# A change to a kernel

A Trainium2 kernel in raw Bass. Each change is traced through the code before it is run; then its result is given, and at the end why.

## The inputs

From the reference program:

~~~python
D_MODEL = 2048
BATCH = 1
SEQ = 256
DEPTH = 1
DEC_BATCH = 8
DEC_SEQ = 4
PAST_LEN = 256
PAGE_SIZE = 128
GDN_HEADS = 8
GDN_DK = 128
GDN_DV = 128
GDN_CONV = 4
GDN_CHUNK = 64
GDN_QK_W = GDN_HEADS * GDN_DK
GDN_V_W = GDN_HEADS * GDN_DV
DSA_HEADS = 8
DSA_KV_HEADS = 2
DSA_HEAD_DIM = 128
IDX_HEADS = 8
IDX_DIM = 64
IDX_SCALE = IDX_HEADS ** -0.5 * IDX_DIM ** -0.5
DSA_TOPK = 256
Q_BLOCK = 128
ROPE_THETA = 500000.0
ROPE_FRACTION = 4
D_FF = 5632
FFN_CONV = 3
NORM_EPS = 1e-6
kernel_name = "hybrid_gdn_dsa_convffn_decode_step"
~~~

The reference program's inputs, by name, type and shape:

~~~text
x_prompt: float32 [1, 256, 2048]
x_sample: float32 [8, 4, 2048]
c_prompt: float32 [1, 2048]
c_sample: float32 [8, 2048]
cache_k: float32 [1, 20, 128, 2, 128]
cache_v: float32 [1, 20, 128, 2, 128]
cache_idx_k: float32 [1, 20, 128, 64]
page_table: int32 [8, 2]
state_gdn: float32 [1, 8, 8, 128, 128]
state_gdn_conv: float32 [1, 8, 3, 3072]
state_ffn_conv: float32 [1, 8, 2, 11264]
w_ada: float32 [1, 2048, 12288]
b_ada: float32 [1, 12288]
g_norm1: float32 [1, 2048]
w_in: float32 [1, 2048, 10328]
w_gdn_conv: float32 [1, 4, 3072]
a_log: float32 [1, 8]
dt_bias: float32 [1, 8]
g_gdn_norm: float32 [1, 128]
w_gdn_out: float32 [1, 1024, 2048]
w_dsa_out: float32 [1, 1024, 2048]
w_o: float32 [1, 2048, 2048]
g_norm2: float32 [1, 2048]
w_up: float32 [1, 2048, 11264]
w_ffn_conv: float32 [1, 3, 11264]
b_ffn_conv: float32 [1, 11264]
w_down: float32 [1, 5632, 2048]
g_final: float32 [2048]
~~~

## The kernel

This version passes the check below. Parts that the changes do not touch are left out, as marked.

~~~python
from contextlib import ExitStack
import numpy as np
import concourse.bass as bass
from concourse import mybir
P = 128
D_MODEL, SEQ, DB, TS = 2048, 256, 8, 4
PAGE, PAST, NPOOL = 128, 256, 20
H, DK, CONV = 8, 128, 4
QH, KV, HD = 8, 2, 128
IH, ID = 8, 64
D_FF, FCONV = 5632, 3
ROPE_THETA, EPS = 500000.0, 1e-6
NS = DB * TS
N = SEQ + NS
NC = 1 + DB
NCP = NC + NC % 2
KT = D_MODEL // P
KS, CT = 4, 2
SLOT = KS * CT * P
RAW, RAW_I, RAW_M, RAW_A = 8, 6, 5, 4
RING, RING_I, RING_A = 4, 3, 2
# ... lines 22 to 25 left out
HB = 4
# ... lines 27 to 33 left out
V_BADA = 0
V_G1 = V_BADA + 6 * KT
V_G2 = V_G1 + KT
V_GF = V_G2 + KT
# ... lines 38 to 41 left out
V_ALL = V_GN + 1
# ... lines 43 to 127 left out
def ffn_slots():
    per, up_of = 4 * (KT // KS) + KT // CT, (0, KT // KS, 2 * (KT // KS) + KT // CT, 3 * (KT // KS) + KT // CT)
    out = []
    for first, count in SUPERS:
# ... lines 132 to 196 left out
def decoder_step(nc, A, O):
    f32, f32r, i32 = mybir.dt.float32, mybir.dt.float32r, mybir.dt.int32
    ALU, ACT, AX = mybir.AluOpType, mybir.ActivationFunctionType, mybir.AxisListType
    ds = bass.ds
    ctx = ExitStack()
    with ctx:
# ... lines 203 to 228 left out
        causal_s, sel, eps_c, one_c = cv["causal_s"], cv["sel"], cv["eps"], cv["one"]
        vec = fixed.take("vec", [P, V_ALL])
        ada = fixed.take("ada", [P, 6 * KT, NC])
# ... lines 232 to 236 left out
        h_hi = fixed.take("h_hi", [P, KT, N], f32r)
        h_lo = fixed.take("h_lo", [P, KT, N], f32r)
# ... lines 239 to 320 left out
        hs = Place(ht_at).take("hs", [P, KT, NS])
        np_.at += 4 * HB * N
        hf = np_.take("hf", [P, HB, SEQ])
        amul = np_.take("amul", [P, KT, NC])
# ... lines 325 to 372 left out
        rsq_s = sm.take("rsq_s", [P, 1])
# ... lines 374 to 389 left out
        assert fp.at <= rows_at
        fh = Place(np_.at)
        hcx = fh.take("hcx", [P, 2 * FT, NS])
        htmp = Place(ht_at).take("htmp", [P, 2 * FT, DB])
# ... lines 394 to 399 stand in the diff
        raw_free = [sem(f"raw_free{i}") for i in range(RAW)]
        hi_ready = sem("hi_ready")
        lo_ready, lo_dve = sem("lo_ready"), sem("lo_dve")
        ring_free = sem("ring_free")
# ... lines 404 to 410 left out
        sq_ready, sq_used, ssq_ready, rs_ready = sem("sq_ready"), sem("sq_used"), sem("ssq_ready"), sem("rs_ready")
        xr_ready, sq_sum = sem("xr_ready"), sem("sq_sum")
        x_in2 = sem("x_in2")
        h_t, h_hi_ready, h_lo_ready = sem("h_t"), sem("h_hi_ready"), sem("h_lo_ready")
        hs_t, hs_hi, hs_lo = sem("hs_t"), sem("hs_hi"), sem("hs_lo")
# ... lines 416 to 431 left out
        x_done = sem("x_done")
# ... lines 433 to 435 left out
        y_ready = sem("y_ready")
        used = [0] * 4
        gbase = {}
        for name, groups, sets in (("ada1", KT // CT, 2), ("in", N_IN, 2), ("go", KT // CT, 4), ("wo", KT // CT, 3),
                                   ("up0", 16, 2), ("dn0", 8, 2), ("up1", 16, 2), ("dn1", 8, 2), ("up2", 12, 2), ("dn2", 8, 2)):
# ... lines 441 to 443 left out
        def grp(name, sets, g, i=0, per=0):
            return g % sets, gbase[name][g % sets] + g // sets + i * (per // sets)
        stretches, uses = [], [0] * RAW
        for first, end, size in ((0, BASE["in"], RAW), (BASE["in"], BASE["ada2"], RAW_I), (BASE["mix"], BASE["go"], RAW_M), (BASE["go"], NSLOTS, RAW)):
# ... lines 448 to 450 left out
        def raw_at(name, j, i=0, per=0):
            s_ = BASE[name] + j
            first, _, size, before = next(t for t in stretches if t[0] <= s_ < t[1])
            return (s_ - first) % size, before[(s_ - first) % size] + (s_ - first) // size + i * (per // size)
        def wait_group(eng, name, g, i=0, per=0):
            if name == "go":
                j, per_j = 2 * g + 1, 2 * per
            elif name[:2] == "dn":
                k = SUPERS[int(name[2])][1]
                j, per_j = k * g + k - 1, k * per
            else:
                j, per_j = 4 * g + 3, 4 * per
# ... lines 463 to 484 left out
        def _(sp):
            def load(r, use, slot):
                sp.wait_ge(raw_free[r], use + 1)
                sp.dma_start(raw[r].rearrange("p k c -> p (k c)"),
                             A["stream"][ds(slot, 1), :, :].rearrange("s p n -> (s p) n")).then_inc(raw_in[r], 16)
            def load_one(r, use, at):
                sp.wait_ge(raw_free[r], use + 1)
                sp.dma_start(raw[r].rearrange("p k c -> p (k c)"), A["stream"][at, :, :]).then_inc(raw_in[r], 16)
# ... lines 493 to 495 left out
            def gather_ik(k):
                b, g, pid = page_of(k)
                u = ID * (b % 2)
                sp.dma_start(ik_c[u:u + ID, b // 2, PAGE * g:PAGE * (g + 1)],
                              A["cik"][ds(pid, 1), :, :].rearrange("s p n -> (s p) n")).then_inc(X["ikl"], 16)
            def gather_kv(k):
                b, g, pid = page_of(k)
                sp.dma_start(kt_c[:, b, :, PAGE * g:PAGE * (g + 1)],
                              A["ck"][ds(pid, 1), :, :].rearrange("s p (k n) -> (s p) k n", k=KV)).then_inc(X["kvl"], 16)
                sp.dma_start(v_c[:, b, g, :],
                              A["cv"][ds(pid, 1), :, :].rearrange("s p n -> (s p) n")).then_inc(X["kvl"], 16)
            for n, (first, end, size, before) in enumerate(stretches):
                if n == 0:
                    for j in range(BASE["in"]):
                        r, use = raw_at("ada1", j)
                        load_one(r, use, ada_slot(j))
                        if j in (9, 13):
                            k0, done = (0, x_in) if j == 9 else (KT // 2, x_in2)
                            sp.dma_start(x[:, k0:k0 + KT // 2, :].rearrange("p k n -> p (k n)"),
                                         A["x"][:, k0 * N:(k0 + KT // 2) * N]).then_inc(done, 16)
                    continue
                if n == 1:
                    for j in range(4 * N_IN):
                        r, use = raw_at("in", j)
                        load_one(r, use, in_slot(j))
                        if j == RAW_I - 1:
                            sp.dma_start(consts[:, CONST_1:], A["consts"][:, CONST_1:]).then_inc(const_in, 16)
                        if j == RAW_I:
                            sp.wait_ge(X["load"], 16)
# ... lines 525 to 535 left out
                if n == 3:
                    for j in range(BASE["ffn"] - BASE["go"]):
                        r, use = raw_at("go", j)
                        if j == RAW_M:
                            sp.wait_ge(G["pe"], g_pe(NPAIR - 1, "s2"))
                        load_one(r, use, go_slot(j) if j < 2 * (KT // CT) else BASE["go"] + j)
                    continue
                loops = (end - first) // size
                with sp.Fori(0, loops) as i:
                    for r in range(size):
                        load(r, i + before[r], i * size + (first + r))
                for r in range(end - first - loops * size):
                    load(r, before[r] + loops, first + loops * size + r)
# ... lines 549 to 557 stand in the diff
            for m in range(2):
                sp.wait_ge(sout[m], 16 * H // 2)
        @block.gpsimd
        def _(pool):
            for r in range(RAW):
                pool.sem_inc(raw_free[r], 1)
            pool.sem_inc(ring_free, RING)
            pool.sem_inc(sq_used, 2)
            pool.sem_inc(h_lo_ready, HB)
            def lo(name, j, i=0, per=0):
                r, _ = raw_at(name, j, i, per)
# ... lines 569 to 578 stand in the diff
                        lo(name, first + j, i, per)
            pool.wait_ge(c_ready, 1)
            nc.gpsimd.tensor_tensor(cact[:, :, 1, :], c_f[:, :, :], cact[:, :, 0, :].bitcast(f32), ALU.subtract).then_inc(c_ready, 1)
            for j in range(4 * N_IN):
                lo("in", j)
            for j in range(NFILL):
# ... lines 585 to 594 stand in the diff
        def _(act):
            A_ = nc.scalar.activation
            act.sem_inc(conv_used, 2)
            for g_ in range(4):
                act.sem_inc(grp_free[g_], 1)
            act.dma_start(c_f[:, :, :].rearrange("p k n -> p (k n)"), A["c"]).then_inc(c_in, 16)
            act.dma_start(consts[:, 0:CONST_1], A["consts"][:, 0:CONST_1]).then_inc(const_in, 16)
            act.dma_start(vec[:, :], A["vec"]).then_inc(const_in, 16)
            act.dma_start(heads_v[:, :], A["heads_v"]).then_inc(const_in, 16)
            act.dma_start(ptab[:, :], A["ptab"]).then_inc(X["load"], 16)
            def hi(name, j, i=0, per=0):
                r, use = raw_at(name, j, i, per)
                q, cnt = split_at(name, j, i, per)
                act.wait_ge(raw_in[r], use * 16 + 16)
                act.wait_ge(ring_free, cnt + (2 if name == "go" and j in (1, 2) else 1) + {"in": RING - RING_I, "mix": RING - RING_I}.get(name, 0))
                A_(w_hi[q], raw[r], ACT.Copy).then_inc(hi_ready, 1)
# ... lines 611 to 613 left out
            A_(cact[:, :, 0, :], c_f[:, :, :], ACT.Copy).then_inc(c_ready, 1)
            def squares_of(n, i, s_, tile_done=None, before=0):
                if tile_done is not None:
                    act.wait_ge(tile_done, i * 2 + (before + s_ + 1))
                act.wait_ge(sq_used, i * 2 + (n - 1) * KT + s_ + 1)
                A_(sq[:, s_, :], x[:, ds(i * 2 + s_, 1), :].rearrange("p k n -> p (k n)"),
                   ACT.Square).then_inc(sq_ready, 1)
            def rms(n):
                act.wait_ge(ssq_ready, n + 1)
                A_(bank[7][:, 0:N], bank[7][:, 0:N], ACT.Ln, bias=eps_c, scale=1.0 / D_MODEL)
                act.drain()
                A_(bank[7][:, 0:N], bank[7][:, 0:N], ACT.Exp, scale=-0.5).then_inc(rs_ready, 1)
# ... lines 626 to 628 left out
            def round_pair(m):
                act.wait_ge(h_t, m + 1)
                act.wait_ge(xr_ready, m // 2 + 1)
                act.wait_ge(h_lo_ready, 2 * m + 2)
                for k in (2 * m, 2 * m + 1):
                    A_(h_hi[:, k, 0:SEQ], x[:, k, 0:SEQ], ACT.Identity, scale=amul[:, k, 0:1], bias=ada[:, k, 0:1])
                    last = A_(hf[:, k % HB, :], x[:, k, 0:SEQ], ACT.Identity, scale=amul[:, k, 0:1], bias=ada[:, k, 0:1])
                last.then_inc(h_hi_ready, 2)
# ... lines 637 to 651 stand in the diff
                        hi("ada1", 4 * n + s_)
                    if s_ == 1 and SQUARE_AT <= n < SQUARE_AT + 4:
                        square_quad(n - SQUARE_AT)
                if n == RMS_AT:
                    act.wait_ge(const_in, 48)
# ... lines 657 to 661 left out
            for j in range(RING_I):
                hi("in", j)
# ... lines 664 to 735 left out
            def rows_a():
# ... lines 737 to 745 left out
                A_(sm_a[:, :], sm_a[:, :], ACT.Ln, bias=one_c[0:H, :]).then_inc(row_act, 1)
# ... lines 747 to 757 left out
            def probs(u):
                act.wait_ge(X["m"], u + 1)
                if u < KV:
                    A_(s_s[:, :], s_s[:, :], ACT.Exp, bias=stat[:, 0, 2:3], scale=sc_, accum_out=stat[:, 1, 2:3]).then_inc(X["p"], 1)
                else:
                    A_(s_p[:, 0:P], s_p[:, 0:P], ACT.Exp, bias=stat[:, 0, 0:1], scale=sc_, accum_out=stat[:, 1, 0:1])
                    A_(s_p[:, P:], s_p[:, P:], ACT.Exp, bias=stat[:, 0, 1:2], scale=sc_, accum_out=stat[:, 1, 1:2]).then_inc(X["p"], 1)
            def probs_t(u):
                act.wait_ge(X["pt"], u + 1)
                A_(p_t[:, :, :].rearrange("p c n -> p (c n)"), bank[5][:, 0:3 * P], ACT.Copy).then_inc(X["pts"], 1)
# ... lines 768 to 770 left out
            for n in range(1, N_IN + 1):
# ... lines 772 to 786 left out
                if n == 2:
                    act.wait_ge(X["iwt"], 1)
                    A_(iw_t[:, :, :].rearrange("p c n -> p (c n)"), bank[6][:, 0:2 * IH], ACT.Copy, scale=IDX_SCALE)
                    A_(iwc[:, :], bank[6][:, 2 * IH:2 * IH + 2], ACT.Copy, scale=IDX_SCALE).then_inc(X["iwd"], 1)
# ... lines 791 to 798 left out
                if n == 5:
# ... lines 800 to 802 left out
                    A_(vtok_s[0:NS, :], bank[5][0:NS, 0:KV * HD], ACT.Copy).then_inc(X["vtd"], 1)
# ... lines 804 to 852 left out
            def pair_round(u):
                act.wait_ge(G["og"], u + 1)
                A_(og[:, 2 * u:2 * u + 2, 0:SEQ], z[:, 2 * u:2 * u + 2, 0:SEQ], ACT.Copy).then_inc(G["oh"], 1)
            def pair_act(u, k):
# ... lines 857 to 859 left out
                if k in range(2, 2 + 2 * LV, 2):
# ... lines 861 to 864 left out
                    A_(x_p[:, :, :].rearrange("p c n -> p (c n)"), bank[3][:, :], ACT.Copy).then_inc(G["xs"], 1)
                if k in (16, 19):
                    m = (k - 16) // 3
                    act.wait_ge(G["pe"], g_pe(u, f"u{m}"))
                    A_(u_t[:, :, :].rearrange("p h n -> p (h n)"), bank[6][:, 2 * m * P:2 * (m + 1) * P], ACT.Copy).then_inc(G["us"], 1)
# ... lines 870 to 875 left out
            def quad_act(s, k):
# ... lines 877 to 882 left out
                if k in (2, 4):
                    act.wait_ge(Q["pe"], q_pe(s, f"x{k // 2 - 1}"))
                    A_(x_s[:, :], bank[7][:, 2 * P:3 * P], ACT.Copy).then_inc(Q["xs"], 1)
# ... lines 886 to 897 left out
                if k == 11:
                    act.wait_ge(Q["pe"], q_pe(s, "u"))
                    A_(u_s[:, :], bank[7][:, 0:P], ACT.Copy).then_inc(Q["us"], 1)
                if k == 13:
# ... lines 902 to 906 left out
                    A_(rsq_s[:, :], rsq_s[:, :], ACT.Exp, scale=-0.5).then_inc(Q["rs"], 1)
# ... lines 908 to 927 left out
            for p in range(NPOS):
# ... lines 929 to 932 left out
                if quad_at(p - 1) and quad_at(p - 1)[1] == QST - 1:
                    s = quad_at(p - 1)[0]
                    act.wait_ge(Q["og"], s + 1)
                    A_(og[:, 4 * s:4 * s + 4, SEQ:], z[:, 4 * s:4 * s + 4, SEQ:], ACT.Copy).then_inc(Q["oh"], 1)
# ... lines 937 to 946 left out
            LA = 4
            act.wait_ge(G["pe"], g_pe(NPAIR - 1, "s2"))
            for j in range(LA):
                hi("go", j)
            act.wait_ge(hist_z, 1)
            act.dma_start(hcx[:, :, 0:HI_F], A["ffn_hist"].rearrange("p (t n) -> p t n", t=2 * FT)).then_inc(hist_in, 16)
            for m in range(KT // CT):
                bs, _ = grp("go", 4, m)
                hi("go", LA + 2 * m)
                hi("go", LA + 2 * m + 1)
                act.wait_ge(mix_part, m + 1)
                for c in range(CT):
                    last = A_(mix[:, CT * m + c, :], bank[2 * bs + c][:, 0:N], ACT.Copy)
                last.then_inc(mix_cast, 1)
                if m % 4 == 3:
                    k0 = m // 4 * (KT // 2)
                    act.dma_start(x[:, k0:k0 + KT // 2, :].rearrange("p k n -> p (k n)"),
# ... lines 964 to 979 stand in the diff
                wait_group(act, name, g, i, per)
                for c in range(CT):
                    A_(y[:, c, 0:SEQ], bank[2 * bs + c][:, 0:SEQ], AC, scale=vec[:, ds(t + (c + V_WF + (FCONV - 1) * 2 * FT), 1)])
                for c in range(CT):
                    A_(fpt[:, ds(t + c, 1), :].rearrange("p k n -> p (k n)"), bank[2 * bs + c][:, SEQ - FCONV + 1:SEQ], AC)
                    last = A_(ftl[:, ds(t + c, 1), :].rearrange("p k n -> p (k n)"), bank[2 * bs + c][:, N - HI_F:N], AC)
                last.then_inc(tap_done, 1)
            def silu_pair(p, t):
                act.wait_ge(y_done, p + 1)
                act.wait_ge(act_done, p + 1)
                for c in range(CT):
                    last = A_(bank[4 + c][:, 0:N], y_g[:, c, :], ACT.Silu, bias=vec[:, ds(t + (c + V_BF), 1)])
# ... lines 992 to 999 left out
            for n, (first, count) in enumerate(SUPERS):
                up = f"up{n}"
                with act.Fori(0, count) as i:
                    for half in range(2):
# ... lines 1004 to 1007 left out
                        hi(up, j + 1, i, 16)
                        silu_pair(p, t)
                        hi(up, j + 2, i, 16)
                        hi(up, j + 3, i, 16)
                        taps(up, g + 1, y_v, t + FT, i, 4)
                        hi(up, j + 4, i, 16)
                        hi(up, j + 5, i, 16)
                        act_round(p, i * FC + CT * half)
                        hi(up, j + 6, i, 16)
                        hi(up, j + 7, i, 16)
                if n < len(SUPERS) - 1:
                    with act.Fori(0, count) as i:
                        for j in range(8, 16):
                            hi(f"dn{n}", j, i, 8)
            act.wait_ge(tap_done, 4 * NCH)
            act.dma_start(O["ffn_tail_s"], ftl[:, :, :].rearrange("p t n -> p (t n)")).then_inc(out_done, 16)
            act.dma_start(O["ffn_tail_p"], fpt[:, :, :].rearrange("p t n -> p (t n)")).then_inc(out_done, 16)
            k = SUPERS[-1][1]
# ... lines 1026 to 1031 stand in the diff
            rms(2)
        @block.vector
        def _(dve):
            V = nc.vector
            T_, S_, STT, CP = V.tensor_tensor, V.tensor_scalar, V.scalar_tensor_tensor, V.tensor_copy
            row = lambda a: a.rearrange("p k n -> p (k n)")
            def ada_rest(j):
# ... lines 1039 to 1041 left out
                T_(rest[r], raw[r], w_hi[q].bitcast(f32), ALU.subtract).then_inc(lo_dve, 1)
# ... lines 1043 to 1046 left out
            def cond_bias(m):
# ... lines 1048 to 1050 left out
                T_(halves(ada), bank[2 * (m % 2) + 1][:, 0:CT * 2 * NCP].rearrange("p (c q n) -> p q c n", c=CT, q=2)[:, :, :, 0:NC],
                   vec[:, V_BADA:V_BADA + 2 * KT].rearrange("p (q k) -> p q k", q=2)[:, :, k:k + CT].unsqueeze(3).to_broadcast([P, 2, CT, NC]),
                   ALU.add).then_inc(grp_free[m % 2], 1)
                dve.drain()
                STT(amul[:, k:k + CT, :], ada[:, KT + k:KT + k + CT, :], 1.0, vec[:, V_G1 + k:V_G1 + k + CT].unsqueeze(2).to_broadcast([P, CT, NC]),
                    ALU.add, ALU.mult).then_inc(h_t, 1)
            def add_squares(q):
# ... lines 1058 to 1061 left out
                T_(sq1[:, t, :], sq1[:, t, :], sq1[:, t + 1, :], ALU.add).then_inc(sq_sum, 1)
            def scale_x(q):
                xq = x[:, 4 * q:4 * q + 4, :]
                T_(xq, xq, bank[7][:, 0:N].unsqueeze(1).to_broadcast([P, 4, N]), ALU.mult).then_inc(xr_ready, 1)
            def lo_pair(m):
                k = 2 * m
                dve.wait_ge(h_hi_ready, k + 2)
                T_(h_lo[:, k:k + 2, 0:SEQ], hf[:, k % HB:k % HB + 2, :], h_hi[:, k:k + 2, 0:SEQ].bitcast(f32),
                   ALU.subtract).then_inc(h_lo_ready, 2)
            tb4 = lambda a: a.rearrange("p k (t b) -> p k t b", b=DB)
            of_b = lambda a: a.unsqueeze(2).to_broadcast([P, 4, TS, DB])
            def samples(b):
# ... lines 1074 to 1077 left out
                T_(tb4(hs[:, k, :]), tb4(hs[:, k, :]), of_b(ada[:, k, 1:NC]), ALU.add).then_inc(hs_t, 1)
            def lo_samples(b):
                k = slice(4 * b, 4 * b + 4)
                dve.wait_ge(hs_hi, b + 1)
                T_(h_lo[:, k, SEQ:], hs[:, k, :], h_hi[:, k, SEQ:].bitcast(f32), ALU.subtract).then_inc(hs_lo, 1)
# ... lines 1083 to 1085 left out
            for n in range(2 * KT // CT):
                for s_ in range(4):
# ... lines 1088 to 1101 left out
                    if s_ == 3 and XR_AT <= n < XR_AT + 4:
                        if n == XR_AT:
                            dve.wait_ge(rs_ready, 1)
                        scale_x(n - XR_AT)
                if n in SAMPLE_AT:
                    samples(SAMPLE_AT[n])
            cond_copy(2 * KT // CT - 1)
            lo_pair(KT // CT - 2)
            cond_bias(KT // CT - 1)
            samples(3)
# ... lines 1112 to 1136 stand in the diff
                bs, _ = grp("in", 2, n)
                tiles, kind = turned_tiles(m)
                dve.wait_ge(X["raw"], m + 1)
                for t_, c in tiles:
                    T_(t_, bank[2 * bs + c][:, 0:N], rope[:, 2 * kind, :], ALU.mult)
# ... lines 1142 to 1147 left out
            def sin_part(n):
                m = TURNED.index(n)
                tiles, kind = turned_tiles(m)
                dve.wait_ge(X["rot"], m + 1)
                for t_, c in tiles:
# ... lines 1153 to 1158 left out
            def rows_part():
# ... lines 1160 to 1178 left out
                T_(rows[:, 3, SEQ:].rearrange("p (t b) -> p t b", b=DB), rows[:, 0, SEQ:].rearrange("p (t b) -> p t b", b=DB),
                   rows[:, 0, N - DB:N].unsqueeze(1).to_broadcast([H, TS, DB]), ALU.subtract).then_inc(row_dve, 1)
# ... lines 1181 to 1201 left out
            sets = [(sc_p[:, 0:P], wk_p[:, 0:P], top8[:, 0, :]), (sc_p[:, P:], wk_p[:, P:], top8[:, 1, :]),
# ... lines 1203 to 1470 left out
            def rest_of(j):
# ... lines 1472 to 1474 left out
                T_(rest[r], raw[r], w_hi[q].bitcast(f32), ALU.subtract).then_inc(lo_dve, 1)
# ... lines 1476 to 1481 left out
            def mix_bias(g):
# ... lines 1483 to 1485 left out
                T_(qc(ada[:, t:t + CT * TB, :]),
                   bank[7][:, TURN_COL:TURN_COL + CT * TB * NCP].rearrange("p (c q n) -> p q c n", c=CT, q=TB)[:, :, :, 0:NC],
                   qc(vec[:, V_BADA + t:V_BADA + t + CT * TB].unsqueeze(2).to_broadcast([P, CT * TB, NC])), ALU.add).then_inc(ada_free, 1)
# ... lines 1489 to 1509 left out
            def pair_lo(u):
                dve.wait_ge(G["oh"], u + 1)
                T_(og[:, H + 2 * u:H + 2 * u + 2, 0:SEQ], z[:, 2 * u:2 * u + 2, 0:SEQ],
                   og[:, 2 * u:2 * u + 2, 0:SEQ].bitcast(f32), ALU.subtract).then_inc(G["ol"], 1)
            ch4 = lambda a: a.rearrange("p (c n) -> p c n", c=4)
            def level_mask(l):
                T_(bt[:, l % 2, :, :], ch4(bank[6][:, :]), lev[:, l, :].unsqueeze(1).to_broadcast([P, 4, P]), ALU.mult).then_inc(G["bt"], 1)
            def pair_dve(u, k):
# ... lines 1518 to 1560 left out
                if k == 18:
                    dve.wait_ge(G["pe"], g_pe(u, "ks"))
# ... lines 1563 to 1584 left out
            def quad_dve(s, k):
                col = lambda m: bank[7][:, m * P:(m + 1) * P]
                if k == 0:
                    dve.wait_ge(Q["pe"], q_pe(s, "kt"))
                    STT(e_s[:, :], col(0), t_q(T_GC, s), cv["neg_s"], ALU.subtract, ALU.min).then_inc(Q["e"], 1)
# ... lines 1590 to 1597 left out
                    T_(bt_s[:, :, :], col(1).unsqueeze(1).to_broadcast([P, 2, P]), lev_s, ALU.mult).then_inc(Q["bt"], 1)
# ... lines 1599 to 1601 left out
                if k == 3:
                    dve.wait_ge(Q["pe"], q_pe(s, "dt0"))
                    tv = tt_s[:, :, :].rearrange("p m n -> p (m n)")
                    T_(tv, tv, bank[7][:, 0:2 * P], ALU.subtract).then_inc(Q["t"], 1)
                if k == 5:
                    dve.wait_ge(Q["pe"], q_pe(s, "dt1"))
                    T_(tt_s[:, 0, :], tt_s[:, 0, :], col(0), ALU.subtract).then_inc(Q["t"], 1)
# ... lines 1609 to 1611 left out
                if k == 10:
                    dve.wait_ge(Q["pe"], q_pe(s, "kt2"))
                    S_(o_s[:, :], col(3), t_q(T_E, s), None, ALU.mult)
                    STT(r_s[:, :], col(2), t_q(T_NE, s), nv_s[:, :], ALU.mult, ALU.add).then_inc(Q["r"], 1)
                if k == 12:
                    dve.wait_ge(Q["pe"], q_pe(s, "oc"))
                    T_(o_s[:, :], o_s[:, :], col(1), ALU.add).then_inc(Q["o"], 1)
                if k == 14:
                    dve.wait_ge(Q["rs"], s + 1)
                    S_(o_s[:, :], o_s[:, :], rsq_s[:, :], t_q(T_C, s), ALU.mult, ALU.mult).then_inc(Q["on"], 1)
# ... lines 1622 to 1631 left out
                if k == 21:
                    dve.wait_ge(Q["pe"], q_pe(s, "ot"))
                    zs = z[:, 4 * s:4 * s + 4, SEQ:]
                    STT(zs, col(0).rearrange("p (h n) -> p h n", h=4), vec[:, V_GN:V_GN + 1], zs, ALU.mult, ALU.mult).then_inc(Q["og"], 1)
# ... lines 1636 to 1639 left out
            for p in range(NPOS):
# ... lines 1641 to 1644 left out
                if quad_at(p - 1) and quad_at(p - 1)[1] == QST - 1:
                    s = quad_at(p - 1)[0]
                    dve.wait_ge(Q["oh"], s + 1)
                    T_(og[:, H + 4 * s:H + 4 * s + 4, SEQ:], z[:, 4 * s:4 * s + 4, SEQ:],
                       og[:, 4 * s:4 * s + 4, SEQ:].bitcast(f32), ALU.subtract).then_inc(Q["ol"], 1)
# ... lines 1650 to 1684 left out
            def residual(bs, t, gate_tile):
                tb = lambda a: a.rearrange("p (t b) -> p t b", b=DB)
                for c in range(CT):
                    xt, gt = row(x[:, ds(t + c, 1), :]), row(ada[:, ds(gate_tile + (t + c), 1), :])
                    STT(xt[:, 0:SEQ], bank[2 * bs + c][:, 0:SEQ], gt[:, 0:1], xt[:, 0:SEQ], ALU.mult, ALU.add)
                for c in range(CT):
                    gt, ps = row(ada[:, ds(gate_tile + (t + c), 1), :]), bank[2 * bs + c][:, SEQ:N]
                    T_(tb(ps), tb(ps), gt[:, 1:NC].unsqueeze(1).to_broadcast([P, TS, DB]), ALU.mult)
                dve.drain()
                for c in range(CT):
                    xt = row(x[:, ds(t + c, 1), :])
                    T_(xt[:, SEQ:], xt[:, SEQ:], bank[2 * bs + c][:, SEQ:N], ALU.add)
                dve.drain()
            dve.wait_ge(hist_in, 16)
            h_old, h_new = hcx[:, :, 0:DB], hcx[:, :, DB:HI_F]
            wf = lambda w_: vec[:, V_WF + w_ * 2 * FT:V_WF + (w_ + 1) * 2 * FT].unsqueeze(2).to_broadcast([P, 2 * FT, DB])
            T_(htmp[:, :, :], h_new, wf(1), ALU.mult)
            T_(h_old, h_old, wf(0), ALU.mult)
# ... lines 1703 to 1708 stand in the diff
                if g % (KT // CT // 2) == 0:
                    dve.wait_ge(x_back[g // (KT // CT // 2)], 16)
                residual(bs, 2 * g, 2 * KT)
                dve.sem_inc(grp_free[bs], 1)
                dve.sem_inc(x_done, 2)
# ... lines 1714 to 1720 stand in the diff
                ps = lambda c: bank[2 * bs + c]
                w_of = lambda c, w_: vec[:, ds(t + (c + V_WF + w_ * 2 * FT), 1)]
                wait_group(dve, name, g, i, per)
                dve.wait_ge(tap_done, n_tap)
                for c in range(CT):
                    STT(y[:, c, SEQ:], ps(c)[:, SEQ:N], w_of(c, 2), row(hcx[:, ds(t + c, 1), :]), ALU.mult, ALU.add)
                for c in range(CT):
                    STT(y[:, c, 1:SEQ], ps(c)[:, 0:SEQ - 1], w_of(c, 1), y[:, c, 1:SEQ], ALU.mult, ALU.add)
                dve.drain()
                for c in range(CT):
                    STT(y[:, c, SEQ + DB:], ps(c)[:, SEQ:N - DB], w_of(c, 1), y[:, c, SEQ + DB:], ALU.mult, ALU.add)
                for c in range(CT):
                    STT(y[:, c, 2:SEQ], ps(c)[:, 0:SEQ - 2], w_of(c, 0), y[:, c, 2:SEQ], ALU.mult, ALU.add)
# ... lines 1734 to 1738 left out
            def up_pair(name, half, first, i):
# ... lines 1740 to 1752 left out
                for c in range(CT):
                    T_(row(act_lo[:, ds(at + c, 1), :]), bank[6 + c][:, 0:N], row(act_hi[:, ds(at + c, 1), :]).bitcast(f32), ALU.subtract)
                dve.drain()
                dve.sem_inc(act_ready, 1)
            for n, (first, count) in enumerate(SUPERS):
                with dve.Fori(0, count) as i:
                    for half in range(2):
                        up_pair(f"up{n}", half, first, i)
                for m in range(KT // CT):
                    bs, _ = grp(f"dn{n}", 2, m)
                    wait_group(dve, f"dn{n}", m)
                    residual(bs, 2 * m, 5 * KT)
# ... lines 1765 to 1777 stand in the diff
            row = lambda a: a.rearrange("p k n -> p (k n)")
            def tr(out, in_, n):
                return nc.tensor.transpose(out, in_, ident[0:n, 0:n])
            def wait_rest(name, j, i, per):
                _, cnt = split_at(name, j, i, per)
# ... lines 1783 to 1790 left out
            def cond_slot(name, out, j, s_, i=0, per=0):
                r, _ = raw_at(name, j, i, per)
# ... lines 1793 to 1797 left out
                wait_rest(name, j, i, per)
# ... lines 1799 to 1815 left out
            def turn(m):
                bs, cnt = grp("ada1", 2, m)
                pe.wait_ge(cond_cp, 2 * m + 4)
                pe.wait_ge(grp_free[bs], cnt + 1)
                for c in range(CT):
# ... lines 1821 to 1831 stand in the diff
                        ins = MM(banks[c][:, 0:N], w_, lo_of(k), start=False, stop=False)
                wait_rest(name, j, i, per)
                for k in range(KS):
                    for c in range(CT):
                        ins = MM(banks[c][:, 0:N], rest[r][:, k, c * P:(c + 1) * P], hi_of(k),
                                 start=False, stop=(last_ and k == KS - 1))
# ... lines 1838 to 1859 stand in the diff
                MM(bank[7][:, 0:N], ones, sq[:, s_ % 2, :], start=(s_ == 0), stop=(s_ == KT - 1)).then_inc(sq_used, 1)
            def norm_end(n):
                pe.wait_ge(sq_used, n * KT + 2)
                pe.sem_inc(ssq_ready, 1)
# ... lines 1864 to 1881 left out
            def rotate(n):
                m = TURNED.index(n)
                tiles, kind = turned_tiles(m)
# ... lines 1885 to 1995 left out
            def token_sums(part):
                m, t = 1 - part // 2, H * (part // 2)
                pe.wait_ge(G["sq"], part // 2 + 1)
# ... lines 1999 to 2037 left out
            for n in range(N_IN):
                bs, cnt = grp("in", 2, n)
                banks = (bank[2 * bs], bank[2 * bs + 1])
                pe.wait_ge(grp_free[bs], cnt + 1)
                for s_ in range(KT // KS):
                    if n == 0:
                        pe.wait_ge(hs_lo, s_ + 1)
                        pe.wait_ge(h_lo_ready, HB + (s_ + 1) * KS)
                        pe.wait_ge(h_hi_ready, (s_ + 1) * KS)
# ... lines 2047 to 2098 left out
            def pair_pe(u, k):
                part = lambda t, ch: qkv[:, t + 2 * u + ch // 2, (ch % 2) * P:(ch % 2 + 1) * P]
# ... lines 2101 to 2264 left out
            ah, al = (lambda k: act_hi[:, k, :]), (lambda k: act_lo[:, k, :])
            for n, (first, count) in enumerate(SUPERS):
                up, dn = f"up{n}", f"dn{n}"
                if n == 0:
                    for g in range(4):
                        group(up, 2, g, 4 * g, 4, hh, hl, norm=None if g else 1)
                peel = 1 if n == 0 else 0
                with pe.Fori(0, count - peel) as i:
                    for g in range(4):
                        group(up, 2, g + 4 * peel, 4 * g + 16 * peel, 4, hh, hl, i, 4, 16)
                if n < len(SUPERS) - 1:
                    with pe.Fori(0, KT // CT // 2) as i:
                        for m in range(2):
# ... lines 2278 to 2288 stand in the diff
    k, c = w.shape
    a = w.reshape(k // (KS * P), KS, P, c // (CT * P), CT * P)
    return a.transpose(3, 0, 2, 1, 4).reshape(c // (CT * P), k // (KS * P), P, SLOT)
def feature_major(a):
# ... lines 2293 to 2296 left out
def kernel(**inputs):
    import concourse.bacc as bacc
    from concourse.bass_utils import run_bass_kernel_spmd
    I = {k: np.asarray(v) for k, v in inputs.items()}
# ... lines 2301 to 2316 left out
    up, dn = slots_of(I["w_up"][0], None), slots_of(I["w_down"][0], None)
# ... lines 2318 to 2366 left out
    kp, ks = split(tokens(o["k"], KV))
# ... lines 2368 to 2379 left out
~~~

## The check

Each version is built for the chip and then run in the instruction-level simulator with its race detector on. The run must end, and the outputs must be finite and agree with the reference within bounds. A version can fail by a data race, a semaphore race, a deadlock, NaN or inf, wrong values, a read of memory that it has not written, or a refusal by the build. The simulator fills memory that was never written with NaN and refuses most reads of bytes that still belong to an earlier tile.

## Change 1, to the kernel above

~~~diff
--- before.py
+++ after.py
@@ -394,6 +394,7 @@
         for q_ in (pl, gq, tp, fh):
             assert q_.at <= nc.sbuf_usable_end, (q_.at, nc.sbuf_usable_end)
         bank = [ctx.enter_context(nc.psum_tensor(f"bank{i}", [P, 512], f32)) for i in range(8)]
+        hs_p = bank[2][:, :].rearrange("p (k n) -> p k n", k=KT)
         def sem(name):
             return ctx.enter_context(nc.semaphore(name))
         raw_in = [sem(f"raw_in{i}") for i in range(RAW)]
@@ -549,9 +550,8 @@
             for j, at in enumerate(ffn_slots()):
                 r, use = raw_at("ffn", j)
                 load_one(r, use, at)
-            for part in range(4):
-                k0, k1 = part * KT // 4, (part + 1) * KT // 4
-                sp.wait_ge(y_ready, k1 // 2)
+            for part, (k0, k1) in enumerate(((0, 5), (5, 10), (10, 14), (14, KT))):
+                sp.wait_ge(y_ready, k1)
                 sp.dma_start(O["y"][:, k0 * N:k1 * N], x[:, k0:k1, :].rearrange("p k n -> p (k n)")).then_inc(out_done, 16)
             sp.wait_ge(out_done, 16 * (7 + 4))
             sp.wait_ge(G["spout"], 16 * NPAIR)
@@ -569,10 +569,6 @@
                 q, cnt = split_at(name, j, i, per)
                 pool.wait_ge(hi_ready, cnt + 1)
                 nc.gpsimd.tensor_tensor(rest[r], raw[r], w_hi[q].bitcast(f32), ALU.subtract).then_inc(lo_ready, 1)
-            def h_rest(base):
-                for k in range(KT):
-                    pool.wait_ge(h_hi_ready, base + k + 1)
-                    nc.gpsimd.tensor_tensor(h_lo[:, k, 0:SEQ], hf[:, k % HB, :], h_hi[:, k, 0:SEQ].bitcast(f32), ALU.subtract).then_inc(h_lo_ready, 1)
             def run(name, first, count, per):
                 with pool.Fori(0, count // per) as i:
                     for j in range(per):
@@ -585,10 +581,7 @@
                 if not ON_DVE[j]:
                     lo("mix", j)
             run("go", 0, BASE["ffn"] - BASE["go"], 8)
-            for j in range(RING):
-                lo("ffn", j)
-            h_rest(KT)
-            for j in range(RING, 8):
+            for j in range(8):
                 lo("ffn", j)
             run("ffn", 8, NSLOTS - BASE["ffn"] - 8, 8)
         @block.scalar
@@ -637,15 +630,17 @@
             def round_samples(b):
                 act.wait_ge(hs_t, b + 1)
                 A_(h_hi[:, 4 * b:4 * b + 4, SEQ:], hs[:, 4 * b:4 * b + 4, :], ACT.Copy).then_inc(hs_hi, 1)
-            def h_round(n):
-                shift = 3 * n * KT
-                act.wait_ge(hs_t, 5)
-                A_(h_hi[:, :, SEQ:], hs[:, :, :], ACT.Copy).then_inc(hs_hi, 1)
+            def tiles_round():
                 for k in range(KT):
+                    if k in (0, 4):
+                        act.wait_ge(hs_t, 5 + k // 4)
+                        ks = slice(0, 4) if k == 0 else slice(4, KT)
+                        A_(h_hi[:, ks, SEQ:], hs_p[:, ks, :], ACT.Copy).then_inc(hs_hi, 1)
                     act.wait_ge(h_t, KT // CT + k + 1)
-                    sh = ada[:, shift + k, 0:1]
-                    A_(h_hi[:, k, 0:SEQ], hf[:, k % HB, :], ACT.Identity, bias=sh)
-                    A_(hf[:, k % HB, :], hf[:, k % HB, :], ACT.Identity, bias=sh).then_inc(h_hi_ready, 1)
+                    A_(h_hi[:, k, 0:SEQ], bank[4 + k % 3][:, 0:SEQ], ACT.Identity,
+                       bias=ada[:, 3 * KT + k, 0:1]).then_inc(h_hi_ready, 1)
+            def early_ln():
+                A_(rsq_s[:, :], eps_c, ACT.Ln, bias=eps_c)
             for n in range(2 * KT // CT):
                 for s_ in range(4):
                     if 4 * n + s_ not in WHOLE:
@@ -964,16 +959,19 @@
                                   A["x"][:, k0 * N:(k0 + KT // 2) * N]).then_inc(x_back[m // 4], 16)
             for j in range(LA, 32):
                 hi("wo", j)
-                if j >= 11 and j % 4 == 3:
+                if j >= 10 and j % 4 == 2:
                     for s_ in range(2):
-                        squares_of(1, (j - 11) // 4, s_, x_done)
-            for g in range(6, KT // 2):
-                for s_ in range(2):
-                    squares_of(1, g, s_, x_done)
+                        squares_of(1, (j - 10) // 4, s_, x_done)
+            for s_ in range(2):
+                squares_of(1, 6, s_, x_done)
+            early_ln()
+            for j in range(LA - 1):
+                hi("ffn", j)
+            for s_ in range(2):
+                squares_of(1, 7, s_, x_done)
             rms(1)
-            for j in range(LA):
-                hi("ffn", j)
-            h_round(1)
+            hi("ffn", LA - 1)
+            tiles_round()
             AC = ACT.Copy
             def taps(name, g, y, t, i=0, per=0):
                 bs, _ = grp(name, 2, g)
@@ -1026,6 +1024,8 @@
             for m in range(KT // CT):
                 for j in range(8 if m == 0 else 7 + k * m, min(7 + k * m + k, k * KT // CT)):
                     hi("dn2", j)
+                if m == KT // CT - 1:
+                    early_ln()
                 act.wait_ge(down_done, (len(SUPERS) - 1) * (KT // CT) + m + 1)
                 for s_ in range(CT):
                     squares_of(2, m, s_)
@@ -1112,25 +1112,42 @@
             lo_pair(KT // CT - 1)
             lo_samples(3)
             dve.drain()
-            def scale_shift(n, sub):
-                gcol = V_G1 if n == 0 else V_G2
-                g_b = vec[:, gcol:gcol + KT].unsqueeze(2).to_broadcast([P, KT, NC])
-                STT(amul[:, :, :], ada[:, (3 * sub + 1) * KT:(3 * sub + 2) * KT, :], 1.0, g_b, ALU.add, ALU.mult)
-                dve.drain()
-                dve.wait_ge(rs_ready, n + 1)
-                tb_ = lambda a: a.rearrange("p k (t b) -> p k t b", b=DB)
-                of_b = lambda a: a.unsqueeze(2).to_broadcast([P, KT, TS, DB])
-                T_(hs[:, :, :], x[:, :, SEQ:], bank[7][:, SEQ:N].unsqueeze(1).to_broadcast([P, KT, NS]), ALU.mult)
-                dve.drain()
-                T_(tb_(hs[:, :, :]), tb_(hs[:, :, :]), of_b(amul[:, :, 1:NC]), ALU.mult)
-                dve.drain()
-                T_(tb_(hs[:, :, :]), tb_(hs[:, :, :]), of_b(ada[:, 3 * sub * KT:(3 * sub + 1) * KT, 1:NC]), ALU.add).then_inc(hs_t, 1)
+            tb16 = lambda a: a.rearrange("p k (t b) -> p k t b", b=DB)
+            of_b16 = lambda a: a.unsqueeze(2).to_broadcast([P, KT, TS, DB])
+            def second_scale():
+                STT(amul[:, :, :], ada[:, 4 * KT:5 * KT, :], 1.0, vec[:, V_G2:V_G2 + KT].unsqueeze(2).to_broadcast([P, KT, NC]), ALU.add, ALU.mult)
+                dve.drain()
+            def second_samples(ks, count):
+                T_(hs_p[:, ks, :], hs[:, ks, :], bank[7][:, SEQ:N].unsqueeze(1).to_broadcast([P, count, NS]), ALU.mult)
+                dve.drain()
+                sh = ada[:, 3 * KT + ks.start:3 * KT + ks.stop, 1:NC].unsqueeze(2).to_broadcast([P, count, TS, DB])
+                T_(tb16(hs_p[:, ks, :]), tb16(hs_p[:, ks, :]), sh, ALU.add).then_inc(hs_t, 1)
+            def second_lo_samples(ks, n):
+                dve.wait_ge(hs_hi, n)
+                T_(h_lo[:, ks, SEQ:], hs_p[:, ks, :], h_hi[:, ks, SEQ:].bitcast(f32), ALU.subtract).then_inc(hs_lo, 1)
+            def second_lo(k):
+                dve.wait_ge(h_hi_ready, KT + k + 1)
+                STT(h_lo[:, k, 0:SEQ], bank[4 + k % 3][:, 0:SEQ], ada[:, 3 * KT + k, 0:1], h_hi[:, k, 0:SEQ].bitcast(f32),
+                    ALU.add, ALU.subtract).then_inc(h_lo_ready, 1)
+            def second_norm():
+                ka, kb = slice(0, 4), slice(4, KT)
+                T_(tb16(hs[:, :, :]), tb16(x[:, :, SEQ:]), of_b16(amul[:, :, 1:NC]), ALU.mult)
+                dve.drain()
+                dve.wait_ge(rs_ready, 2)
+                second_samples(ka, 4)
                 for k in range(KT):
-                    dve.wait_ge(h_lo_ready, n * KT + k + 1)
-                    STT(hf[:, k % HB, :], x[:, k, 0:SEQ], amul[:, k, 0:1], bank[7][:, 0:SEQ], ALU.mult, ALU.mult).then_inc(h_t, 1)
+                    if k >= 2:
+                        second_lo(k - 2)
+                    if k >= 3:
+                        dve.wait_ge(h_lo_ready, KT + HB + k - 2)
+                    STT(bank[4 + k % 3][:, 0:SEQ], x[:, k, 0:SEQ], amul[:, k, 0:1], bank[7][:, 0:SEQ], ALU.mult, ALU.mult).then_inc(h_t, 1)
                     if k == 1:
-                        dve.wait_ge(hs_hi, 5)
-                        T_(h_lo[:, :, SEQ:], hs[:, :, :], h_hi[:, :, SEQ:].bitcast(f32), ALU.subtract).then_inc(hs_lo, 1)
+                        second_lo_samples(ka, 5)
+                        second_samples(kb, KT - 4)
+                    if k == 3:
+                        second_lo_samples(kb, 6)
+                second_lo(KT - 2)
+                second_lo(KT - 1)
             bc4 = lambda a, s: a.to_broadcast(s)
             def cos_part(n):
                 m = TURNED.index(n)
@@ -1703,6 +1720,7 @@
             dve.drain()
             T_(h_new, h_new, wf(0), ALU.mult)
             T_(h_old, h_old, htmp[:, :, :], ALU.add)
+            second_scale()
             for g in range(KT // CT):
                 bs, _ = grp("wo", 3, g)
                 wait_group(dve, "wo", g)
@@ -1714,7 +1732,7 @@
             dve.sem_inc(act_done, 1)
             dve.sem_inc(sil_done, 1)
             dve.sem_inc(act_hi_done, 1)
-            scale_shift(1, 1)
+            second_norm()
             dve.drain()
             def taps(name, g, y, t, n_tap, i, per):
                 bs, _ = grp(name, 2, g)
@@ -1765,13 +1783,8 @@
                     dve.sem_inc(grp_free[bs], 1)
                     dve.sem_inc(down_done, 1)
             dve.wait_ge(rs_ready, 3)
-            with dve.Fori(0, KT // 2) as i:
-                for s_ in range(2):
-                    k = i * 2 + s_
-                    xt = row(x[:, ds(k, 1), :])
-                    last = STT(xt, xt, vec[:, ds(k + V_GF, 1)], bank[7][:, 0:N], ALU.mult, ALU.mult)
-                dve.drain()
-                dve.sem_inc(y_ready, 1)
+            for k in range(KT):
+                STT(x[:, k, :], x[:, k, :], vec[:, V_GF + k:V_GF + k + 1], bank[7][:, 0:N], ALU.mult, ALU.mult).then_inc(y_ready, 1)
         @block.tensor
         def _(pe):
             MM = nc.tensor.matmul
@@ -1821,11 +1834,13 @@
                     last = MM(bank[2 * bs + 1][:, c * 2 * NCP:(c + 1) * 2 * NCP], cond_t[0:32 + 2 * NCP, c * P:(c + 1) * P],
                               cv["folds"][0:32 + 2 * NCP, 0:2 * NCP], start=True, stop=True)
                 last.then_inc(cond_done, 1)
-            def slot(name, j, hi_of, lo_of, banks, first, last_, i=0, per=0):
+            def slot(name, j, hi_of, lo_of, banks, first, last_, i=0, per=0, tiles=None):
                 r, _ = raw_at(name, j, i, per)
                 q, cnt = split_at(name, j, i, per)
                 pe.wait_ge(hi_ready, cnt + 1)
                 for k in range(KS):
+                    if tiles is not None:
+                        pe.wait_ge(h_lo_ready, tiles + k + 1)
                     for c in range(CT):
                         w_ = w_hi[q][:, k, c * P:(c + 1) * P]
                         MM(banks[c][:, 0:N], w_, hi_of(k), start=(first and k == 0), stop=False)
@@ -1838,22 +1853,21 @@
                         if k == 0 and c == 0:
                             ins.then_inc(ring_free, 1)
                 ins.then_inc(raw_free[r], 1)
-            def group(name, sets, g, j0, nslots, hi_t, lo_t, i=0, per_g=0, per_j=0, norm=None, chunk=None, mixed=False):
+            def group(name, sets, g, j0, nslots, hi_t, lo_t, i=0, per_g=0, per_j=0, norm=None, chunk=None, mixed=False, within=None):
                 bs, cnt = grp(name, sets, g, i, per_g)
                 banks = (bank[2 * bs], bank[2 * bs + 1])
                 pe.wait_ge(grp_free[bs], cnt + 1)
                 for s_ in range(nslots):
-                    if norm is not None and s_ == 0:
-                        pe.wait_ge(hs_lo, 5)
-                    if norm is not None:
-                        pe.wait_ge(h_lo_ready, norm * KT + HB + (s_ + 1) * KS)
-                        pe.wait_ge(h_hi_ready, norm * KT + (s_ + 1) * KS)
+                    if norm is not None and s_ < 2:
+                        pe.wait_ge(hs_lo, 5 + s_)
                     if mixed:
                         pe.wait_ge(mix_done, 2 * s_ + 2)
                     if chunk is not None:
                         pe.wait_ge(act_ready, 2 * (chunk + s_) + 2)
                     slot(name, j0 + s_, lambda k: hi_t(s_ * KS + k), lambda k: lo_t(s_ * KS + k), banks,
-                         s_ == 0, s_ == nslots - 1, i, per_j)
+                         s_ == 0, s_ == nslots - 1, i, per_j, None if norm is None else norm * KT + HB + s_ * KS)
+                    if within is not None and s_ == 1:
+                        within()
             hh, hl = (lambda k: h_hi[:, k, :]), (lambda k: h_lo[:, k, :])
             def norm_part(n, s_):
                 pe.wait_ge(sq_ready, 4 + (n - 1) * KT + s_ + 1)
@@ -2278,11 +2292,11 @@
                             group(dn, 2, m, count * m, count, ah, al, i, 2, 2 * count, chunk=first)
                 else:
                     for m in range(KT // CT):
-                        group(dn, 2, m, count * m, count, ah, al, chunk=first)
-                        for s_ in range(CT * m - 2 * CT, CT * m - CT):
-                            if s_ >= 0:
+                        def sums(m=m):
+                            for s_ in range(CT * m - CT, CT * m):
                                 norm_part(2, s_)
-            for s_ in range(KT - 2 * CT, KT):
+                        group(dn, 2, m, count * m, count, ah, al, chunk=first, within=sums if m else None)
+            for s_ in range(KT - CT, KT):
                 norm_part(2, s_)
             norm_end(2)
 def slots_of(w, tiles):
~~~

### Trace

1. The diff, in order.
 - `hs_p` names bank 2 as [P, 16, 32].
 - SP stores y in four uneven parts on `y_ready` >= k1.
 - Pool loses `h_rest` and runs `lo("ffn", 0..7)` directly.
 - ACT: `tiles_round` replaces `h_round` (banks 2, 4, 5, 6; `hs_t`, `hs_hi`, `h_t`, `h_hi_ready`). `early_ln` writes `rsq_s`. The `wo` squares and the first four `ffn` roundings are reordered. An `early_ln` enters dn2.
 - DVE: `second_scale`, `second_norm` and helpers replace `scale_shift` (hs, `hs_p`, banks 4 to 6, bank 7, h_lo). The final scaling is unrolled.
 - PE: `slot` gains per-tile waits (`tiles`), `group` gains `within`. The dn2 sums of squares (bank 7, `sq_ready`, `sq_used`) move inside group m.

2. Bank 2. `wo` has 3 sets, so g = 7 uses banks 2 and 3. DVE's `residual` for g = 7 ends in a drain before `second_norm` writes `hs_p`. Could PE's up0 g = 1 (also banks 2 and 3) overwrite it? Group 0 comes first on PE and waits `hs_lo` >= 5 at s_ = 0 and >= 6 at s_ = 1. The fifth and sixth increments come from the two `second_lo_samples`, the last readers of `hs_p`, and each of those waits for ACT's `hs_hi` 5 or 6. `second_samples(kb)` writes after `hs_hi` 5, and ACT reads again only at `hs_t` 6. The bank is closed for both engine pairs.

3. Banks 4, 5, 6. At k = 0, 1, 2 DVE writes banks 4, 5, 6. At k = 3, `second_lo(1)` runs first and the write of bank 4 waits `h_lo_ready` >= 16+4+1 = 21, which is tile 0's h_lo. `second_lo(0)` had waited `h_hi_ready` 17, so ACT has finished reading bank 4. At k = 15 the wait is 33, tile 12's increment, and bank 4 is again the one reused. `second_lo(k)` reads a bank that ACT has left, and DVE writes a different bank than the one ACT holds. For k = 0 and 1, `wo` g = 5 left banks 4 and 5 through residual. Nothing printed uses bank 6 here.

4. Counts of the tile path. `h_lo_ready` starts at HB = 4, gains 16 in the first norm and 16 here. PE waits 16+4+4*s_+k+1, from 21 to 36: exact. Each h_lo increment follows that tile's h_hi. `hs_t` goes 4, 5, 6, matching ACT's 5 + k//4 at k = 0 and 4. ACT at k = 4 needs `hs_t` 6, which DVE gives at its k = 1 after `hs_hi` 5 and `h_hi_ready`-independent work, so no cycle arises.

5. `second_scale` writes amul, whose own drain precedes its readers. `hs` shares `ht_at` with `htmp`. The last `htmp` read is ahead on DVE, and the residual drains separate it from the write of `hs`. `early_ln` reads only the eps constant, and its target `rsq_s` is no longer needed. The final loop increments `y_ready` 16 times, and SP waits 5, 10, 14, 16: exact.

6. `wo` squares. hi("wo", 10) precedes squares of pair 0. With four `w_hi` buffers it needs slot 6 released, earlier than the old 11 and slot 7. hi("ffn", 0..2) needs `wo` slots 28 to 30, issued by group 7 of PE. The `norm_part(1, ...)` calls stand in left-out lines, so their placement cannot be followed. The move of the squares is to an earlier point except pair 7, which stands after `hi("ffn", 2)`.

7. dn2 on PE. SUPERS[-1] has count 3 (12 up groups, 4 per count), so group m holds slots 3m, 3m+1, 3m+2. With m = 1, `within` runs after s_ = 1, so slots 0 to 4 are issued and slot 5 is not. `sums(1)` calls `norm_part(2, 0)`, which waits `sq_ready` >= 4+16+0+1 = 21. Who raises it to 21? The first square of `squares_of(2, 0, 0)` on ACT.

8. ACT's order there. For m = 0, k = 3: `for j in range(8 if m == 0 else 7 + k * m, min(7 + k * m + k, k * KT // CT))` gives j = 8, 9. Only after `hi("dn2", 8)` and `hi("dn2", 9)` come the `down_done` wait and the squares. Each `hi` waits `ring_free` >= cnt + 1 (the name is "dn2", so no extra term). The semaphore starts at RING = 4 and PE adds one per slot, in the rest phase of `slot`.

9. Numbers, counting from dn2's slot 0 with everything before it released: after slots 0 to 4, the value is 4 + 5 = 9. j = 8 needs 9 and passes. j = 9 needs 10, that is, slot 5's increment. PE issues slot 5 only after `sums(1)` returns, and `sums(1)` waits for a square that ACT issues only after j = 9. The cycle is PE `sq_ready` 21, ACT `ring_free`, PE slot 5.

10. Could the offset hide it? `split_at` is left out, but `w_hi` is a ring of RING = 4 buffers: the in and mix stretches add RING - RING_I to reach 3, and in dn2 `cnt + 1` against 4 initial units gives 4. Slot 9 shares slot 5's buffer, so a wait that let j = 9 through before slot 5 would overwrite weights still to be read. The go loop shows the same depth: `hi("go", 4+2m+1)` needs slot 2m+1, the end of group m. The old placement avoids the cycle: after group m it needs squares of m-2, hence j up to 3m+3 and slot 3m-1, already issued. The new one needs squares of m-1, hence j up to 3m+6 and slot 3m+2, one slot ahead of PE.

11. Does another engine release it? `ring_free` is raised at start-up by Pool and then by PE's slots; `sq_ready` for these squares comes from ACT alone. The Trainium skill's overview page says that engines have separate instruction streams and synchronize through semaphores, so ACT's stream cannot jump the `ring_free` wait. Bank 7 itself would be safe at m = 1, because group 0 has waited every `act_ready`, but that does not help.

12. Weighing: the second norm's PSUM reuse closes on its semaphores, and no wrong value was found. The wait cycle at dn2 group 1 holds on every schedule, because ACT's and PE's orders are fixed. The forecast is that the run stops there with PE, ACT, and then DVE and SP waiting.

Verdict before the run: it deadlocks (chance of passing: 4 in 100).

### Result

The version deadlocked.

~~~text
DeadlockException: Deadlock detected!
simulate(): machine quiescent with 19 timeline(s) still parked — deadlock:
  Core 0: PE waits for ACT, ACT waits for PE.
  The program has branches, so an instruction said to be still to come may never run.
  Core 0: PE is stuck at I-21552 (Matmult, kernel.py:1874): sq_ready (Sem133) is 20 and must be >= 21. ACT I-6051 (Activation, kernel.py:612) would add 1, but comes 2 instructions after I-6048, where ACT is stuck; 15 more instructions would add to it.
  Core 0: ACT is stuck at I-6048 (Activation, kernel.py:6
~~~

## Trying a fix

Steps 7 to 9 found this cycle: PE is in `sums(1)` with `sq_ready` 20 of 21, and ACT, whose text is cut, fits `hi("dn2", 9)`. A repair must put each square before roundings beyond PE's slot 3m+1; shortening ACT's lead by one keeps `within` mid-group.

~~~diff
--- before.py
+++ after.py
@@ -1023,5 +1023,5 @@
             k = SUPERS[-1][1]
             for m in range(KT // CT):
-                for j in range(8 if m == 0 else 7 + k * m, min(7 + k * m + k, k * KT // CT)):
+                for j in range(8 if m == 0 else 6 + k * m, min(6 + k * m + k, k * KT // CT)):
                     hi("dn2", j)
                 if m == KT // CT - 1:
~~~

Before the squares of pair M, ACT now rounds up to slot 3M+8, which needs slot 3M+4 released; that is the last slot PE issues before `sums(M+1)`. The ranges still cover slots 8 to 23 once each. `sq_used` asks pair M only for sums through M, so no new cycle appears. The remaining risk is an undetected fault in the tail: `early_ln`, the unrolled final scaling, the uneven stores or the values. Chance of passing: 86 in 100.

The patched version passed the check.

The run confirms that with one slot less of lead the build and the simulator pass; the patched version was not run on a chip. The patch cures the wait cycle and gives up one slot of ACT's rounding ahead of the squares. By the same counts, calling `within()` after the group's last slot would also break the cycle; that was not run. The cause's "before roundings beyond PE's slot 3m+1" is loose to the point of being false: roundings up to slot 3m+5 may stand first, since they need slots up to 3m+1.

## Why change 1 failed

The deciding rule is in the code's semaphore counts: a rounding placed ahead of an awaited square must need only slots that PE issues ahead of its wait. Before the change, the sums after group m needed the squares of pair m-2, so every slot needed by the roundings ahead of those squares had already been issued. A chip would hang too, since the Trainium skill's overview has each engine run its own stream and synchronize only through semaphores; not run.

The trace in hindsight. The forecast was right. Steps 7 to 9 decided it, and their counts hold. Step 6 is false in "to an earlier point except pair 7": pair 6 stays where it was, after `hi("wo", 31)`; only pairs 0 to 5 move earlier. Step 10 inferred the ring depth because `split_at` is left out, and the results agree with it. Step 6 also left open the placement of `norm_part(1, ...)`; the later stop in dn2 shows that the second norm did not block. The doubts on the reuse of banks 2 and 4 to 6 are settled for the simulator by the patched version, which keeps that code.

To carry over. When a wait moves from after a group of slots to the middle of it, count the other engine's prefetches that stand before the awaited increment, and check that the slot which frees each one is issued before the new wait.
